# A change to a kernel

A Trainium2 kernel in raw Bass. Each change is traced through the code before it is run; then its result is given, and at the end why.

## The inputs

From the reference program:

~~~python
D_MODEL = 1024
BATCH = 1
SEQ = 256
DEPTH = 2
CHUNK = 64
Q_BLOCK = 2 * CHUNK
N_META = 16
HEAD_DIM = 64
ATT_W = D_MODEL // 2
ATT_HEADS = ATT_W // HEAD_DIM
CONV_W = D_MODEL // 4
CONV_K = 31
POOL_W = D_MODEL // 4
POOL_WINDOWS = (2, 4, 8, 16)
POOL_GROUPS = len(POOL_WINDOWS)
POOL_GROUP_W = POOL_W // POOL_GROUPS
N_BRANCH = 3
IN_W = 3 * ATT_W + ATT_HEADS + 2 * CONV_W + POOL_W + N_BRANCH * D_MODEL
D_FF = ((8 * D_MODEL // 3 + 127) // 128) * 128
N_EXPERTS = 8
TOP_K = 2
D_FF_EXPERT = 7 * D_MODEL // 2
N_DENSE = (DEPTH + 1) // 2
N_MOE = DEPTH // 2
NEG_INF = -1e30
kernel_name = "hybrid_fox_conformer_pool_moe_trunk"
_drawn_inputs = setup_inputs
def setup_inputs(seed: int = 0) -> dict:
    key = jax.random.key(seed)
    ks = iter(jax.random.split(key, 32))
    nrm = lambda shape, s: jax.random.normal(next(ks), shape, jnp.float32) * s
    gain = lambda shape: 1.0 + nrm(shape, 0.02)
    return {
        "x": nrm((BATCH, SEQ, D_MODEL), 1.0),
        "meta": nrm((N_META, D_MODEL), 1.0),
        "norm_mix": gain((DEPTH, D_MODEL)),
        "w_in": nrm((DEPTH, D_MODEL, IN_W), D_MODEL ** -0.5),
        "b_in": nrm((DEPTH, IN_W), 0.02),
        "q_norm": gain((DEPTH, HEAD_DIM)),
        "k_norm": gain((DEPTH, HEAD_DIM)),
        "w_attn_o": nrm((DEPTH, ATT_W, D_MODEL), ATT_W ** -0.5),
        "conv_w": nrm((DEPTH, CONV_K, CONV_W), CONV_K ** -0.5),
        "conv_b": nrm((DEPTH, CONV_W), 0.02),
        "conv_ln_g": gain((DEPTH, CONV_W)),
        "conv_ln_b": nrm((DEPTH, CONV_W), 0.02),
        "w_conv_o": nrm((DEPTH, CONV_W, D_MODEL), CONV_W ** -0.5),
        "pool_w": nrm((DEPTH, POOL_GROUPS, POOL_GROUP_W, POOL_GROUP_W), POOL_GROUP_W ** -0.5),
        "pool_scale": gain((DEPTH, POOL_W)),
        "w_pool_o": nrm((DEPTH, POOL_W, D_MODEL), POOL_W ** -0.5),
        "w_out": nrm((DEPTH, D_MODEL, D_MODEL), D_MODEL ** -0.5),
        "norm_ffn": gain((DEPTH, D_MODEL)),
        "w_ff_gate": nrm((N_DENSE, D_MODEL, D_FF), D_MODEL ** -0.5),
        "w_ff_up": nrm((N_DENSE, D_MODEL, D_FF), D_MODEL ** -0.5),
        "w_ff_down": nrm((N_DENSE, D_FF, D_MODEL), D_FF ** -0.5),
        "w_router": nrm((N_MOE, D_MODEL, N_EXPERTS), D_MODEL ** -0.5),
        "b_router": nrm((N_MOE, N_EXPERTS), 0.01),
        "w_e_gate": nrm((N_MOE, N_EXPERTS, D_MODEL, D_FF_EXPERT), D_MODEL ** -0.5),
        "w_e_up": nrm((N_MOE, N_EXPERTS, D_MODEL, D_FF_EXPERT), D_MODEL ** -0.5),
        "w_e_down": nrm((N_MOE, N_EXPERTS, D_FF_EXPERT, D_MODEL), D_FF_EXPERT ** -0.5),
    }
def setup_inputs(seed=0):
    import zlib
    import numpy as np
    out = dict(_drawn_inputs(seed))
    spreads = {}
    factors = {'q_norm': 4.259,
     'k_norm': 3.847,
     'pool_scale': 2.718,
     'conv_b': 3.209,
     'conv_ln_g': 3.131,
     'conv_ln_b': 4.129,
     'b_router': 2.857}
    for name, (base, spread) in spreads.items():
        noise = np.random.default_rng([zlib.crc32(name.encode()), seed]).standard_normal(out[name].shape)
        drawn = base * np.exp(spread * noise) if base else spread * noise
        out[name] = __import__('jax').numpy.asarray(drawn.astype(out[name].dtype))
    for name, factor in factors.items():
        out[name] = (out[name] * factor).astype(out[name].dtype)
    return out
~~~

## The kernel

This version passes the check below. Parts that the changes do not touch are left out, as marked.

~~~python
from contextlib import ExitStack
import numpy as np
import concourse.bass as bass
from concourse import mybir
ALU = mybir.AluOpType
ACT = mybir.ActivationFunctionType
F32 = mybir.dt.float32
F32R = mybir.dt.float32r
I32 = mybir.dt.int32
U32 = mybir.dt.uint32
AX_X = mybir.AxisListType.X
P = 128
BANK = 512
BANKS = 8
def trunk_program(nc, x, meta, norm_mix, w_in, b_in, q_norm, k_norm, w_attn_o, conv_w, conv_b, conv_ln_g,
                  conv_ln_b, w_conv_o, pool_w, pool_scale, w_pool_o, w_out, norm_ffn, w_ff_gate, w_ff_up,
                  w_ff_down, w_router, b_router, w_e_gate, w_e_up, w_e_down, out):
    _, SEQ, D = x.shape
    META = meta.shape[0]
    DEPTH, _, IN_W = w_in.shape
    HD = q_norm.shape[1]
    ATT_W = w_attn_o.shape[1]
    HEADS = ATT_W // HD
    TAPS, CONV_W = conv_w.shape[1:]
    GROUPS, GW = pool_w.shape[1:3]
    POOL_W = GROUPS * GW
    D_FF = w_ff_gate.shape[2]
    EXPERTS, D_FE = w_e_gate.shape[1], w_e_gate.shape[3]
    L = META + SEQ
    assert DEPTH == 2 and SEQ == 2 * P and META == 16 and 2 * HD == P and 2 * GW == P
    KD = D // P
    QT = ATT_W // P
    CT = CONV_W // P
    PT_ = POOL_W // P
    GT = 3 * KD
    FT = D_FF // P
# ... lines 37 to 45 left out
    TOK = [(0, META), (META, P), (META + P, P)]
    S_COL = {2: (0, L), 1: (L, META + P), 0: (L + META + P, META)}
    SW = L + META + P + META
# ... lines 49 to 59 left out
        for i, part in enumerate("qkv"):
# ... lines 61 to 76 left out
    RING = 3
# ... lines 78 to 85 left out
    ESEQ += [("d", FB - 1, h) for h in range(2)]
    EB = len(ESEQ)
    epos = {b: n for n, b in enumerate(ESEQ)}
    assert EB % RAW == 0 and EB % SPLIT == 0
# ... lines 90 to 111 stand in the diff
            order += [("gate", l, GATES_H + 2 * h + 1), ("pt", l, h), ("ptm", l, h)]
        order += [("yc", l, d) for d in range(KD)] + [("pv", l, HEADS - 1)]
        order += [("yp", l, d) for d in range(KD)] + [("ya", l, d) for d in range(KD)]
# ... lines 115 to 122 stand in the diff
    NU = len(order)
    F_PG, F_T, F_O = 2, 3, 3 + FB
    EF = F_O + 4
    U_PG, U_H, U_T, U_O = 2, 3, 4, 3 + 2 * FB
    EU = U_O + 4
    ctx = ExitStack()
    with ctx:
# ... lines 130 to 133 left out
        psum = [ctx.enter_context(nc.psum_tensor(f"bank{i}", [P, BANK], F32)) for i in range(BANKS)]
# ... lines 135 to 137 left out
        ident = sb("ident", [P, P])
        ones = sb("ones", [P, P])
        mean_ones = sb("mean_ones", [P, P])
        head_ones = sb("head_ones", [P, P])
        tri = sb("tri", [P, 3, L])
# ... lines 143 to 150 left out
        pw = sb("pw", [P, DEPTH, PT_, P])
# ... lines 152 to 158 left out
        ls = sb("ls", [P, 3 * HEADS])
        ftok = sb("ftok", [P, 3 * HEADS])
        frow = sb("frow", [HEADS, L])
# ... lines 162 to 180 left out
        def at(plan, name, shape, dt=F32, over=None):
# ... lines 182 to 187 left out
        top["mixers"] = top["ffn"] = base + 4 * RING * HB
        gates = at("mixers", "gates", [P, 3, KD, L])
        qkT = at("mixers", "qkT", [P, 2 * QT, L])
        fbm = at("mixers", "fbm", [P, HEADS, SW])
        mT = qkT
# ... lines 193 to 198 stand in the diff
        assert top["ffn"] <= top["mixers"]
        hn_hi = at("mixers", "hn_hi", [P, KD, L], F32R)
        hn_lo = at("mixers", "hn_lo", [P, KD, L], F32R)
        m_hi, m_lo = hn_hi, hn_lo
        vT = at("mixers", "vT", [P, QT, L])
# ... lines 204 to 216 left out
        hid = at("mixers", "hidden", [P, CT, L], over="cy")
# ... lines 218 to 227 left out
        rms = at("mixers", "rms", [P, 2, L])
        rstd = at("mixers", "rstd", [P, 2, L])
        silu = at("mixers", "silu", [P, 2, L])
# ... lines 231 to 252 left out
        s_par = [sem(f"params_loaded{l}") for l in range(DEPTH)]
# ... lines 254 to 256 left out
        block_high = sem("block_high_part")
        block_low = sem("block_low_part")
# ... lines 259 to 265 left out
        hid_high = sem("hidden_high_part")
        hid_ready = sem("hidden_ready")
        landed = [sem(f"expert_block_landed{i}") for i in range(RAW)]
        psum_ready = sem("psum_ready")
# ... lines 270 to 275 left out
        pool_step = sem("pool_step")
# ... lines 277 to 288 left out
        qk_sq = sem("qk_sq")
        qk_root = sem("qk_root")
        qk_ready = sem("qk_ready")
        fg_log = sem("forget_log")
        ls_ready = sem("log_sigmoid_ready")
# ... lines 294 to 300 left out
        silu_ready = sem("silu_ready")
# ... lines 302 to 312 left out
        e_full = sem("expert_unit_ready")
        e_taken = sem("expert_units_taken")
        hi_ready = sem("high_part_ready")
        lo_ready = sem("low_part_ready")
        split_used = sem("split_block_used")
        e_scalar = sem("expert_scalar_step")
        N_PAR = [15 + 4, 15 + 4 + 2]
        def tokens_of(l):
            return 0 if l == 0 else META
        class Splitter:
            def __init__(self, make):
                self.make, self.n = make, 0
            def before(self, name):
                while self.n < NB and splittable(self.n) < (unit[name] if name else NU):
                    self.make(self.n)
                    self.n += 1
# ... lines 329 to 332 left out
        def block_parts(name):
            n = index[name]
            _, _, k, c = blocks[n]
            return [w[:, n % SPLIT, 0:k * c].rearrange("p (k n) -> p k n", k=k) for w in (w_hi, w_lo)]
        C_MIX, C_FFN = 0, KD
        C_Q = 2 * KD
        C_K = C_Q + QT
        C_V = C_K + QT
# ... lines 341 to 350 left out
        def pcol(l, c):
            return par[:, 2 * l, c:c + 1]
# ... lines 353 to 364 left out
        for i in range(FT // 2):
            last_unit["ff_gate", i] = ("ffg", 2 * i + 1)
            last_unit["ff_up", i] = ("ffu", 2 * i + 1)
        KB = (FT + 3) // 4
        for half in range(2):
            last_unit["ff_down", half, KB - 1] = ("ffd", 4 * half + 3)
            for k in range(KB - 1):
# ... lines 372 to 378 stand in the diff
            return unit[last_unit[name]]
        def wait_used(eng, n):
            name = blocks[n][0]
            if name in down_used_at:
                eng.wait_ge(down_used, down_used_at[name])
            else:
                eng.wait_ge(psum_ready, unit[last_unit[name]] + 1)
        def free_unit(eng, name):
            n = unit[name]
            if n >= BANKS:
                eng.wait_ge(taken, n - BANKS + 1)
            return psum[n % BANKS]
        def ready_unit(eng, name):
            eng.wait_ge(psum_ready, unit[name] + 1)
            return psum[unit[name] % BANKS]
        def wait_taken(eng, name):
            eng.wait_ge(taken, unit[name] + 1)
# ... lines 396 to 411 left out
        class Steps:
            def __init__(self, eng, semaphore):
                self.eng, self.semaphore, self.n = eng, semaphore, 0
# ... lines 415 to 418 left out
            def settle(self, n=None):
                self.eng.wait_ge(self.semaphore, self.n if n is None else n)
        def load_params(eng, l):
            r = rows[:, 2 * l, :]
            for at, src in ((C_MIX, norm_mix[l]), (C_FFN, norm_ffn[l]), (C_Q, b_in[l, 0:COL_F]),
                            (C_CONV, b_in[l, COL_CONV:IN_W]), (C_CB, conv_b[l]), (C_LG, conv_ln_g[l]),
                            (C_LB, conv_ln_b[l]), (C_PS, pool_scale[l])):
                v = src.rearrange("(r p) -> r p", p=P)
                eng.dma_start(r[at:at + v.shape[0], :], v).then_inc(s_par[l], 16)
            for at, src in ((C_QN, q_norm), (C_KN, k_norm)):
                for b in range(2):
                    eng.dma_start(r[at:at + 1, b * HD:(b + 1) * HD], src[l:l + 1, :]).then_inc(s_par[l], 16)
            eng.dma_start(rows[0:NT, 2 * l + 1, :], conv_w[l].rearrange("k (c p) -> (k c) p", p=P)).then_inc(s_par[l], 16)
            eng.dma_start(bf_bc[:, l, :], b_in[l:l + 1, COL_F:COL_CONV].broadcast_to([P, HEADS])).then_inc(s_par[l], 16)
            eng.dma_start(wf[:, l], w_in[l][:, COL_F:COL_CONV].rearrange("(k p) n -> p k n", p=P)).then_inc(s_par[l], 16)
            eng.wait_ge(pw_zeroed, 1)
            for g in range(GROUPS):
                b = GW * (g % 2)
                eng.dma_start(pw[b:b + GW, l, g // 2, b:b + GW], pool_w[l, g]).then_inc(s_par[l], 16)
        block = ctx.enter_context(nc.Block())
        @block.sync
        def _(sp):
            sp.dma_start(xload, x[0].rearrange("(j p) n -> p j n", p=P)).then_inc(s_x, 16)
            sp.dma_start(mload, meta).then_inc(s_x, 16)
            for n, (name, src, k, cols_) in enumerate(blocks):
                if n >= RING:
                    sp.wait_ge(block_low, n - RING + 1)
                dst = block_shape(raw, n % RING, n).rearrange("p (k n) -> p k n", k=k)
                sp.dma_start(dst, src).then_inc(slot_full[n % RING], 16)
                if n == 2 * RING:
                    for l in range(1, DEPTH):
                        load_params(sp, l)
                    sp.dma_start(wr[:, :, :], w_router[0].rearrange("(k p) n -> p k n", p=P)).then_inc(s_par[1], 16)
                    sp.dma_start(br_bc[:, :], b_router.broadcast_to([P, EXPERTS])).then_inc(s_par[1], 16)
            def expert_block(e, b):
                kind, i, h = ESEQ[b]
                if kind == "d":
                    r = (2 * i + h) * 2 * P
                    src = w_e_down[0][bass.ds(e, 1), r:r + 2 * P, :].rearrange("a (k p) n -> p (a k) n", p=P)
                else:
                    w, r = (w_e_gate if kind == "g" else w_e_up), h * D // 2
                    src = w[0][bass.ds(e, 1), r:r + D // 2, i * BANK:(i + 1) * BANK].rearrange("a (k p) n -> p (a k) n", p=P)
                dst = raw[:, b % RAW, :].rearrange("p (k n) -> p k n", k=2 if kind == "d" else 4)
                sp.dma_start(dst, src).then_inc(landed[b % RAW], 16)
            for b in range(RAW):
                if b < RING:
                    sp.wait_ge(block_low, max(n for n in range(NB) if n % RING == b) + 1)
# ... lines 466 to 490 left out
        def _(pool):
# ... lines 492 to 506 left out
            def low_part(n):
                pool.wait_ge(block_high, n + 1)
                pool.tensor_tensor(block_shape(w_lo, n % SPLIT, n), block_shape(raw, n % RING, n),
                                   block_shape(w_hi, n % SPLIT, n).bitcast(F32), ALU.subtract).then_inc(block_low, 1)
            split = Splitter(low_part)
            for l in range(DEPTH):
                if l > 0:
                    split.before(("norm", l))
                    pool.wait_ge(psum_ready, unit["norm", l] + 1)
                steps.did(pool.memset(psa[:, :, 0:PAD_P], 0.0))
                steps.did(pool.memset(psb[:, :, 0:PAD_P], 0.0))
                split.before(("pool", l, PT_ - 1))
                wait_taken(pool, ("pool", l, PT_ - 1))
                def shifted(dst, src, n, tiles):
# ... lines 521 to 530 stand in the diff
                    steps.settle()
                    steps.did(pool.tensor_scalar(poolo[b:b + GW, c, PAD_P:], total[b:b + GW, c, 2 * PAD_P:], 1.0 / w, None, ALU.mult))
                    if l == 0 and g == 0:
# ... lines 534 to 539 stand in the diff
                split.before(("fbc", l, HEADS - 1))
                wait_taken(pool, ("fbc", l, HEADS - 1))
                steps.did(pool.tensor_copy(fbm[:, :, S_COL[1][0]:S_COL[1][0] + S_COL[1][1]], fbm[:, :, 0:S_COL[1][1]]))
                steps.settle()
                steps.did(pool.tensor_copy(fbm[0:META, :, S_COL[0][0]:S_COL[0][0] + META], fbm[0:META, :, 0:META]))
# ... lines 545 to 554 left out
        def _(pe):
            def need(name):
                pe.wait_ge(block_low, index[name] + 1)
            def project(name, w, c0, rhs, kts, t0=0):
                bank = free_unit(pe, name)
                for kt in range(kts):
                    x_h, x_l = rhs(kt)
                    for n, (w_part, x) in enumerate(((w[0], x_h), (w[0], x_l), (w[1], x_h))):
                        mm = nc.tensor.matmul(bank[:, t0:L], w_part[:, kt, c0:c0 + P], x, start=(kt == 0 and n == 0), stop=(kt == kts - 1 and n == 2))
                mm.then_inc(psum_ready, 1)
            def projects(part, l, first, last, rhs, t0=0):
                for i in range(first, last):
                    if i % 2 == 0:
                        need((part, l, i // 2))
                    project((part, l, i), block_parts((part, l, i // 2)), i % 2 * P, rhs[0] if i == first else rhs[1], KD, t0)
            def norm_sum(name, k):
                bank = free_unit(pe, name)
                for kt in range(KD):
                    pe.wait_ge(sq_ready, k * KD + kt + 1)
                    mm = nc.tensor.matmul(bank[:, 0:L], ones[:, :], sq[:, kt, :], start=(kt == 0), stop=(kt == KD - 1))
# ... lines 575 to 585 left out
            def turn_params(l):
                pe.wait_ge(s_par[l], 16 * N_PAR[l])
                for n, height in ((2 * l, NA), (2 * l + 1, NT)):
                    bank = free_unit(pe, ("param", n))
                    nc.tensor.transpose(bank[:, 0:height], rows[0:height, n, :], ident[0:height, 0:height]).then_inc(psum_ready, 1)
            for l in range(DEPTH):
# ... lines 592 to 595 left out
                def normed(kt):
                    return hn_hi[:, kt, :], hn_lo[:, kt, :]
                def wait_normed(kt):
                    pe.wait_ge(hn_ready, 2 * l * KD + kt + 1)
                    return normed(kt)
                projects("conv", l, 0, 2 * CT, (wait_normed, normed))
# ... lines 602 to 607 stand in the diff
                    mm = nc.tensor.matmul(bank[:, 0:L], mean_ones[:, :], cy[:, c, :], start=(c == 0), stop=(c == CT - 1))
# ... lines 609 to 615 stand in the diff
                    mm = nc.tensor.matmul(bank[:, 0:L], mean_ones[:, :], csq[:, c, :], start=(c == 0), stop=(c == CT - 1))
                mm.then_inc(psum_ready, 1)
                for c in range(PT_):
# ... lines 619 to 628 stand in the diff
                        mm = nc.tensor.matmul(bank[0:n, j * HEADS:(j + 1) * HEADS], hn[:, kt, a:a + n], wf[:, l, kt, :],
                                              start=(kt == 0), stop=(kt == KD - 1))
                mm.then_inc(psum_ready, 1)
                for j, (a, n) in enumerate(TOK):
                    bank = free_unit(pe, ("vtok", l, j))
                    wait_taken(pe, ("v", l, QT - 1))
                    for i in range(QT):
                        tr = nc.tensor.transpose(bank[0:n, i * P:(i + 1) * P], vT[:, i, a:a + n], ident[:, :])
                    tr.then_inc(psum_ready, 1)
# ... lines 638 to 667 stand in the diff
                    if h == 0:
                        pe.wait_ge(qk_ready, (l + 1) * 2 * QT)
                    for j in score_tiles(l):
                        a, n = TOK[j]
                        c0, keys = S_COL[j]
                        mm = nc.tensor.matmul(bank[0:n, c0:c0 + keys], qkT[b:b + HD, i, a:a + n], qkT[b:b + HD, QT + i, 0:keys],
                                              start=True, stop=True)
                    mm.then_inc(psum_ready, 1)
# ... lines 676 to 722 left out
                    return mixed(kt)
                projects("out", l, 0, KD, (wait_mixed, mixed), t0)
                if l == 0:
                    norm_sum(("norm", "ffn"), 1)
# ... lines 727 to 737 stand in the diff
                            need(("ff_down", half, k))
                            w = block_parts(("ff_down", half, k))
                            ks = min(4, FT - 4 * k)
                            for d in range(4):
                                if k == 0:
                                    banks.append(free_unit(pe, ("ffd", 4 * half + d)))
                                for kt in range(ks):
# ... lines 745 to 747 left out
                                    for n, (w_part, x) in enumerate(((w[0], hid_hi), (w[0], hid_lo), (w[1], hid_hi))):
                                        mm = nc.tensor.matmul(banks[d][:, 0:L], w_part[:, kt, d * P:(d + 1) * P], x[:, f, :],
# ... lines 750 to 765 left out
            for j in range(2):
                a = TOK[j + 1][0]
                for kt in range(KD):
                    mm = nc.tensor.matmul(bank[:, j * EXPERTS:(j + 1) * EXPERTS], hT[:, kt, a:a + P], wrg[:, kt, :],
# ... lines 770 to 773 left out
            for c, terms in enumerate((((strict, 0),), ((ones[:, :], 0), (strict, 1)), ((ones[:, :], 0), (ones[:, :], 1)))):
                if c == 2:
                    mm.then_inc(split_used, SPLIT)
                for n, (lhs, j) in enumerate(terms):
                    mm = nc.tensor.matmul(bank[:, c * EXPERTS:(c + 1) * EXPERTS], lhs, mask[:, j, 0:EXPERTS],
# ... lines 779 to 784 left out
            def split_matmuls(bank, terms, w_h, w_l, first, last):
                n, total = 0, 3 * len(terms)
                for which in range(2):
                    for x_h, x_l, k, c in terms:
                        for lhs in ((x_h, x_l), (x_h,))[which]:
                            w = (w_h, w_l)[which]
                            mm = nc.tensor.matmul(bank[:, :], lhs, w[:, k, c:c + BANK], start=(first and n == 0), stop=(last and n == total - 1))
                            n += 1
                return mm
            with pe.Fori(0, jobs) as job:
# ... lines 795 to 798 left out
                for u in range(2):
                    bank = psum[4 + u]
                    for d in range(4):
                        kt = 4 * u + d
                        for j in range(2):
                            mm = nc.tensor.matmul(bank[:, d * P:(d + 1) * P], xs[:, j, kt * P:(kt + 1) * P],
# ... lines 805 to 820 left out
                def down(i):
                    wait_etaken(pe, job, U_T + 2 * i)
                    for h in range(2):
                        b = epos["d", i, h]
                        block_split(b)
                        for half in range(2):
                            terms = [(act_hi[:, f * P:(f + 1) * P], act_lo[:, f * P:(f + 1) * P], f - 2 * h, half * BANK)
                                     for f in range(2 * h, 2 * h + 2)]
                            mm = split_matmuls(psum[6 + half], terms, weight_rows(w_hi, b), weight_rows(w_lo, b),
# ... lines 830 to 848 left out
                    nc.tensor.matmul(psum[4 + u % 2][:, :], pgT[:, j * P:(j + 1) * P], ytok[:, half * BANK:(half + 1) * BANK],
                                     start=True, stop=True).then_inc(e_full, 1)
        @block.scalar
        def _(act_e):
            a_ = nc.scalar.activation
            steps = Steps(act_e, act_step)
            load_params(act_e, 0)
            def high_part(n):
                act_e.wait_ge(slot_full[n % RING], 16 * (n // RING + 1))
                if n >= SPLIT:
                    wait_used(act_e, n - SPLIT)
                a_(block_shape(w_hi, n % SPLIT, n), block_shape(raw, n % RING, n), ACT.Copy).then_inc(block_high, 1)
            split = Splitter(high_part)
            def high_normed(n):
                for kt in range(KD):
                    act_e.wait_ge(hn_raw, n * KD + kt + 1)
                    a_(hn_hi[:, kt, :], hn[:, kt, :], ACT.Copy).then_inc(hn_high, 1)
            def root(n):
                split.before((("norm", 0), ("norm", "ffn"), ("norm", 1))[n])
                wait_taken(act_e, (("norm", 0), ("norm", "ffn"), ("norm", 1))[n])
                a_(rms[:, 0, :], rms[:, 0, :], ACT.Sqrt).then_inc(root_ready, 1)
            def squares(n):
                for kt in range(KD):
                    split.before(residual(n, kt))
                    wait_taken(act_e, residual(n, kt))
                    a_(sq[:, kt, :], hT[:, kt, :], ACT.Square).then_inc(sq_ready, 1)
            for l in range(DEPTH):
# ... lines 876 to 879 left out
                for c in range(CT):
                    split.before(("conv", l, CT + c))
                    wait_taken(act_e, ("conv", l, CT + c))
                    a_(conv_in[:, CT + c, :], conv_in[:, CT + c, :], ACT.Sigmoid).then_inc(glu_gate, 1)
# ... lines 884 to 890 stand in the diff
                    a_(csq[:, c, :], cy[:, c, :], ACT.Square).then_inc(centred_sq, 1)
                split.before(("var", l))
                wait_taken(act_e, ("var", l))
                a_(rms[:, 1, :], rms[:, 1, :], ACT.Sqrt).then_inc(ln_root, 1)
                for c in range(CT):
# ... lines 896 to 905 stand in the diff
                steps.settle()
# ... lines 907 to 912 stand in the diff
                    bank = ready_unit(act_e, ("pv", l, h))
                    a_(att_hi[b:b + HD, h // 2, t0:], bank[b:b + HD, t0:L], ACT.Copy).then_inc(att_high, 1)
                for h in range(HEADS):
                    s = sc[:, h % 2, :]
                    split.before(("s", l, h))
                    for n, j in enumerate(score_tiles(l)):
                        m, (c0, keys) = TOK[j][1], S_COL[j]
                        act_e.wait_ge(max_ready, scored(l, h, n) + 1)
                        a_(s[0:m, c0:c0 + keys], s[0:m, c0:c0 + keys], ACT.Exp, bias=nmax[0:m, h % 2, j:j + 1],
                           accum_out=rsum[0:m, h % 2, j:j + 1]).then_inc(exp_ready, 1)
                    act_e.wait_ge(rinv_ready, l * HEADS + h + 1)
# ... lines 924 to 930 left out
                wait_taken(act_e, ("gate", l, GT - 1))
                for b in (1, 2, 0):
                    for d in range(0, KD, 4):
                        g = gates[:, b, d:d + 4, t0:]
                        a_(g, g, ACT.Sigmoid).then_inc(gate_ready, 1)
                high_values(HEADS - 1)
                for d in range(KD):
                    split.before(("ya", l, d))
                    act_e.wait_ge(m_raw, l * KD + d + 1)
                    a_(m_hi[:, d, t0:], mT[:, d, t0:], ACT.Copy).then_inc(m_high, 1)
                if l == 0:
# ... lines 942 to 956 stand in the diff
                if j > 0:
                    act_e.wait_ge(ss_ready, j)
                a_(tok_sq, hacc[:, j, :], ACT.Square, accum_out=ss[:, j:j + 1]).then_inc(ss_ready, 1)
            act_e.wait_ge(sms_ready, 1)
            a_(srt[:, :], sms[:, :], ACT.Sqrt).then_inc(srt_ready, 1)
            act_e.wait_ge(gap_ready, 1)
            a_(pexp[:, :], gap[:, :], ACT.Exp).then_inc(pexp_ready, 1)
            act_e.wait_ge(routed, 3)
            jobs = act_e.value_load(n_jobs[0:1, 0:1], min_val=EXPERTS, max_val=MAX_JOBS)
            with act_e.Fori(0, jobs) as job:
                split = [0]
                def high_parts(upto):
                    for b in range(split[0], min(upto + 1, EB)):
                        act_e.wait_ge(landed[b % RAW], job * (16 * (EB // RAW)) + 16 * (b // RAW + 1))
# ... lines 971 to 992 left out
        def _(dve):
# ... lines 994 to 996 left out
            def frees(name, instruction, count=1):
                assert unit[name] == freed[0], (name, freed[0])
                freed[0] += count
                instruction.then_inc(taken, count)
# ... lines 1001 to 1024 left out
                    frees(("param", n), v.tensor_copy(par[:, n, 0:height], bank[:, 0:height]))
# ... lines 1026 to 1042 left out
            for l in range(DEPTH):
# ... lines 1044 to 1067 left out
                                ins.then_inc(conv_done, 1)
                per = -(-TAPS // (2 * QT - 1))
                for i in range(2 * QT):
                    name = ("qk"[i // QT], l, i % QT)
# ... lines 1072 to 1086 stand in the diff
                steps.did(v.reciprocal(rstd[:, 1, :], rms[:, 1, :]))
                steps.settle()
                for c in range(CT):
                    v.scalar_tensor_tensor(cy[:, c, :], cy[:, c, :], pcol(l, C_LG + c), rstd[:, 1, :], ALU.mult, ALU.mult).then_inc(ln_scaled, 1)
# ... lines 1091 to 1095 left out
                for c in range(PT_):
                    v.tensor_tensor(pool_lo[:, c, :], poolo[:, c, :], pool_hi[:, c, :].bitcast(F32), ALU.subtract).then_inc(pool_split, 1)
                for c in range(CT):
                    dve.wait_ge(conv_act, 2 * (l * CT + c + 1))
# ... lines 1100 to 1106 stand in the diff
                    steps.did(v.reciprocal(rstd[:, i % 2, :], silu[:, i % 2, :]))
                    steps.settle()
                    v.scalar_tensor_tensor(qkT[:, i, :], qkT[:, i, :], qgain[:, i // QT:i // QT + 1], rstd[:, i % 2, :],
                                           ALU.mult, ALU.mult).then_inc(qk_ready, 1)
                def take_gate(g):
                    bank = ready_unit(dve, ("gate", l, g))
                    frees(("gate", l, g), v.tensor_scalar(gates[:, g // KD, g % KD, t0:], bank[:, t0:L], pcol(l, C_GATE + g), None, ALU.add))
# ... lines 1114 to 1117 left out
                for j, (_, n) in enumerate(TOK):
                    bank = ready_unit(dve, ("vtok", l, j))
                    if j == 0:
                        dve.wait_ge(pool_mix, (l + 1) * PT_)
# ... lines 1122 to 1146 stand in the diff
                for h in range(HEADS):
                    bank = ready_unit(dve, ("s", l, h))
                    tiles = score_tiles(l)
                    for j in tiles:
# ... lines 1151 to 1185 left out
                for d in range(KD):
                    gated("ya", 0, 2, d)
                    wait_taken(dve, ("ya", l, d))
                    v.tensor_tensor(mT[:, d, t0:], gates[:, 0, d, t0:], gates[:, 1, d, t0:], ALU.add).then_inc(m_raw, 1)
# ... lines 1190 to 1192 left out
                for d in range(KD):
                    bank = ready_unit(dve, ("out", l, d))
                    frees(("out", l, d), v.tensor_tensor(hT[:, d, t0:], bank[:, t0:L], hT[:, d, t0:], ALU.add))
                if l == 0:
                    norm(("norm", "ffn"), 1, 0, C_FFN)
                    def low_hidden(f):
# ... lines 1199 to 1211 stand in the diff
                        frees(("ffd", d), v.tensor_tensor(hT[:, d, :], bank[:, 0:L], hT[:, d, :], ALU.add))
            steps.did(v.tensor_tensor(wrg[:, :, :], wr[:, :, :],
                                      par[:, 2 * (DEPTH - 1), C_FFN:C_FFN + KD].unsqueeze(2).broadcast_to([P, KD, EXPERTS]), ALU.mult))
            v.tensor_copy(lg[:, :, :], pos[:, :, 0:8]).then_inc(wrg_ready, 1)
# ... lines 1216 to 1222 left out
            v.tensor_scalar(sms[:, :], ss[:, :], 1.0 / D, EPS_RMS, ALU.mult, ALU.add).then_inc(sms_ready, 1)
# ... lines 1224 to 1343 left out
~~~

## The check

Each version is built for the chip and then run in the instruction-level simulator with its race detector on. The run must end, and the outputs must be finite and agree with the reference within bounds. A version can fail by a data race, a semaphore race, a deadlock, NaN or inf, wrong values, a read of memory that it has not written, or a refusal by the build. The simulator fills memory that was never written with NaN and refuses most reads of bytes that still belong to an earlier tile. The race detector takes semaphore waits and drains, with what follows from them, as order. Queue order serves between TensorE's matmuls and transposes, except in the row-tile case below; on another engine it does not order a compute instruction's write after an earlier compute instruction's read, whatever the distance. It also counts as data races, when nothing orders them, two engines on one PSUM bank and 32-partition quadrant, reads included; two matmuls from different row tiles of one tiling mode into one bank and quadrant; and two Pool instructions in which different Q7 cores both read or both write the same 16 partitions, the cores being counted from each operand's start partition. A wait on an engine's compute instruction covers its earlier compute instructions. Most reads of SBUF or PSUM bytes last written under another tensor's name are refused, padding included.

## Change 1, to the kernel above

~~~diff
--- before.py
+++ after.py
@@ -90,22 +90,23 @@
     MAX_JOBS = EXPERTS + 2 * SEQ // (P + 1)
     TABLE = MAX_JOBS + 1
     order = []
-    GATES_F, GATES_H = 5, GT - 2 * HEADS
+    GATES_F, GATES_H = 2, GT - 2 * HEADS
+    QK_AFTER = [(0, 1), (2,), (3,), (4,), (5,), (6,), (7,), ()]
+    assert 2 * QT == 8 == GATES_H
     for kt in range(KD):
         order.append(("x", kt))
     for l in range(DEPTH):
         order += [("norm", l)] + ([("param", 0), ("param", 1)] if l == 0 else [])
         order += [("conv", l, i) for i in range(2 * CT)] + [("pool", l, i) for i in range(PT_)]
         order += [("q", l, i) for i in range(QT)] + [("k", l, i) for i in range(QT)]
-        order += [("mean", l)] + ([("param", 2), ("param", 3)] if l == 0 else [])
-        order += [("v", l, i) for i in range(QT)]
+        order += [("v", l, 0), ("mean", l)] + ([("param", 2), ("param", 3)] if l == 0 else [])
+        order += [("v", l, i) for i in range(1, QT)]
         order += [("var", l)] + [("mix", l, i) for i in range(PT_)]
-        order += [("qk_ms", l, i) for i in range(2 * QT)]
         order += [("fg", l)] + [("vtok", l, j) for j in range(3)]
-        order += [("gate", l, g) for g in range(GATES_F)]
-        order += [("ftok", l), ("frow", l)] + [("gate", l, GATES_F)]
-        order += [("fbc", l, h) for h in range(HEADS)]
-        order += [("gate", l, g) for g in range(GATES_F + 1, GATES_H)]
+        for g in range(GATES_H):
+            order += [("gate", l, g)] + [("qk_ms", l, i) for i in QK_AFTER[g]]
+            order += [("ftok", l), ("frow", l)] if g == GATES_F else []
+            order += [("fbc", l, h) for h in range(HEADS)] if g == GATES_F + 1 else []
         for h in range(HEADS):
             order += [("s", l, h), ("gate", l, GATES_H + 2 * h)]
             order += [("pv", l, h - 1)] if h else []
@@ -115,8 +116,8 @@
         order += [("out", l, d) for d in range(KD)]
         if l == 0:
             order += [("norm", "ffn")]
-            for f in range(FT):
-                order += [("ffg", f), ("ffu", f)]
+            for f in range(0, FT, 2):
+                order += [("ffg", f), ("ffg", f + 1), ("ffu", f), ("ffu", f + 1)]
             order += [("ffd", d) for d in range(KD)]
     order += [("htok", n) for n in range(4)] + [("logit",), ("pos",)]
     unit = {name: n for n, name in enumerate(order)}
@@ -193,6 +194,7 @@
         hn = at("mixers", "hn", [P, KD, L], over="gates")
         load_at = at("mixers", "loaded", [P, 3 * D], over="fbm")
         xload = load_at[:, 0:2 * D].rearrange("p (j n) -> p j n", j=2)
+        qk_squares = gates[:, 2, :, :]
         mload = load_at[0:META, 2 * D:3 * D]
         hid_hi = at("ffn", "hid_hi", [P, FT, L], F32R)
         hid_lo = at("ffn", "hid_lo", [P, FT, L], F32R)
@@ -372,7 +374,7 @@
                 down_used_at["ff_down", half, k] = half * (KB - 1) + k + 1
         def splittable(n):
             if n < SPLIT:
-                return unit["x", KD - 1] + 0.5
+                return unit["x", (KD // 2, KD - 1, KD - 1)[n]] + 0.5
             name = blocks[n - SPLIT][0]
             if name in down_used_at:
                 return unit["ffd", 4 * name[1]] - 1 + (name[2] + 1) / (KB + 1)
@@ -521,10 +523,13 @@
                     steps.settle()
                     steps.did(pool.tensor_tensor(dst[:, tiles, PAD_P:], src[:, tiles, PAD_P:],
                                                  src[:, tiles, PAD_P - n:PAD_P + L - n], ALU.add))
+                split.before(("q", l, 0))
                 shifted(psa, ppad, 1, slice(0, 2))
                 shifted(psb, psa, 2, slice(0, 2))
+                split.before(("q", l, 2))
                 shifted(psa, psb, 4, slice(1, 2))
                 shifted(psb, psa, 8, slice(1, 2))
+                split.before(("k", l, 0))
                 for g in range(GROUPS):
                     b, c, w = GW * (g % 2), g // 2, 2 ** (g + 1)
                     total = (psa, psb)[g % 2]
@@ -534,6 +539,8 @@
                         pool.wait_ge(rcnt_ready, 1)
                     steps.did(pool.tensor_tensor(poolo[b:b + GW, c, 0:PAD_P], total[b:b + GW, c, PAD_P:2 * PAD_P],
                                                  rcnt[b:b + GW, c, :], ALU.mult))
+                    if g % 2:
+                        split.before((("k", l, 2), ("v", l, 0))[g // 2])
                 steps.settle()
                 for c in range(PT_):
                     pool.tensor_tensor(poolo[:, c, :], poolo[:, c, :], ppad[:, c, PAD_P:], ALU.subtract).then_inc(pool_mix, 1)
@@ -602,6 +609,7 @@
                 projects("pool", l, 0, PT_, (normed, normed))
                 for part in "qk":
                     projects(part, l, 0, QT, (normed, normed))
+                projects("v", l, 0, 1, (normed, normed))
                 bank = free_unit(pe, ("mean", l))
                 for c in range(CT):
                     pe.wait_ge(conv_done, l * CT + c + 1)
@@ -609,7 +617,7 @@
                 mm.then_inc(psum_ready, 1)
                 if l == 0:
                     turn_params(1)
-                projects("v", l, 0, QT, (normed, normed))
+                projects("v", l, 1, QT, (normed, normed))
                 bank = free_unit(pe, ("var", l))
                 for c in range(CT):
                     pe.wait_ge(centred_sq, l * CT + c + 1)
@@ -619,10 +627,6 @@
                     bank = free_unit(pe, ("mix", l, c))
                     pe.wait_ge(pool_mix, l * PT_ + c + 1)
                     nc.tensor.matmul(bank[:, 0:L], pw[:, l, c, :], poolo[:, c, :], start=True, stop=True).then_inc(psum_ready, 1)
-                for i in range(2 * QT):
-                    bank = free_unit(pe, ("qk_ms", l, i))
-                    pe.wait_ge(qk_sq, l * 2 * QT + i + 1)
-                    nc.tensor.matmul(bank[:, 0:L], head_ones[:, :], fbm[:, i, 0:L], start=True, stop=True).then_inc(psum_ready, 1)
                 bank = free_unit(pe, ("fg", l))
                 for j, (a, n) in enumerate(TOK):
                     for kt in range(KD):
@@ -638,30 +642,33 @@
                 def gate_tile(g):
                     rhs = lambda kt: (hn_hi[:, kt, t0:], hn_lo[:, kt, t0:])
                     projects("gate", l, g, g + 1, (rhs, rhs), t0)
-                for g in range(GATES_F):
+                for g in range(GATES_H):
                     gate_tile(g)
-                pe.wait_ge(ls_ready, l + 1)
-                bank = free_unit(pe, ("ftok", l))
-                for j, (a, n) in enumerate(TOK):
-                    for i in range(j + 1):
-                        m = TOK[i][1]
-                        mm = nc.tensor.matmul(bank[0:n, j * HEADS:(j + 1) * HEADS], tri[0:m, i, a:a + n],
-                                              ls[0:m, i * HEADS:(i + 1) * HEADS], start=(i == 0), stop=(i == j))
-                mm.then_inc(psum_ready, 1)
-                bank = free_unit(pe, ("frow", l))
-                for i, (a, n) in enumerate(TOK):
-                    mm = nc.tensor.matmul(bank[0:HEADS, 0:L], ls[0:n, i * HEADS:(i + 1) * HEADS], tri[0:n, i, :],
-                                          start=(i == 0), stop=(i == 2))
-                mm.then_inc(psum_ready, 1)
-                gate_tile(GATES_F)
-                for h in range(HEADS):
-                    bank = free_unit(pe, ("fbc", l, h))
-                    if h == 0:
-                        wait_taken(pe, ("frow", l))
-                    nc.tensor.matmul(bank[:, 0:L], ident[0:HEADS, h:h + 1].broadcast_to([HEADS, P]), frow[:, :],
-                                     start=True, stop=True).then_inc(psum_ready, 1)
-                for g in range(GATES_F + 1, GATES_H):
-                    gate_tile(g)
+                    for i in QK_AFTER[g]:
+                        bank = free_unit(pe, ("qk_ms", l, i))
+                        pe.wait_ge(qk_sq, l * 2 * QT + i + 1)
+                        nc.tensor.matmul(bank[:, 0:L], head_ones[:, :], qk_squares[:, i, :], start=True, stop=True).then_inc(psum_ready, 1)
+                    if g == GATES_F:
+                        pe.wait_ge(ls_ready, l + 1)
+                        bank = free_unit(pe, ("ftok", l))
+                        for j, (a, n) in enumerate(TOK):
+                            for i in range(j + 1):
+                                m = TOK[i][1]
+                                mm = nc.tensor.matmul(bank[0:n, j * HEADS:(j + 1) * HEADS], tri[0:m, i, a:a + n],
+                                                      ls[0:m, i * HEADS:(i + 1) * HEADS], start=(i == 0), stop=(i == j))
+                        mm.then_inc(psum_ready, 1)
+                        bank = free_unit(pe, ("frow", l))
+                        for i, (a, n) in enumerate(TOK):
+                            mm = nc.tensor.matmul(bank[0:HEADS, 0:L], ls[0:n, i * HEADS:(i + 1) * HEADS], tri[0:n, i, :],
+                                                  start=(i == 0), stop=(i == 2))
+                        mm.then_inc(psum_ready, 1)
+                    if g == GATES_F + 1:
+                        for h in range(HEADS):
+                            bank = free_unit(pe, ("fbc", l, h))
+                            if h == 0:
+                                wait_taken(pe, ("frow", l))
+                            nc.tensor.matmul(bank[:, 0:L], ident[0:HEADS, h:h + 1].broadcast_to([HEADS, P]), frow[:, :],
+                                             start=True, stop=True).then_inc(psum_ready, 1)
                 def scores(h):
                     b, i = HD * (h % 2), h // 2
                     bank = free_unit(pe, ("s", l, h))
@@ -727,11 +734,11 @@
                     def ffn_normed(kt):
                         pe.wait_ge(hn_ready, KD + kt + 1)
                         return normed(kt)
-                    for f in range(FT):
+                    for i in range(FT // 2):
                         for part, name in (("ff_gate", "ffg"), ("ff_up", "ffu")):
-                            if f % 2 == 0:
-                                need((part, f // 2))
-                            project((name, f), block_parts((part, f // 2)), f % 2 * P, ffn_normed if f == 0 else normed, KD)
+                            need((part, i))
+                            for f in (2 * i, 2 * i + 1):
+                                project((name, f), block_parts((part, i)), f % 2 * P, ffn_normed if (name, f) == ("ffg", 0) else normed, KD)
                     for half in range(2):
                         banks = []
                         for k in range(KB):
@@ -884,7 +891,7 @@
                 for i in range(2 * QT):
                     split.before(("qk"[i // QT], l, i % QT))
                     wait_taken(act_e, ("qk"[i // QT], l, i % QT))
-                    a_(fbm[:, i, 0:L], qkT[:, i, :], ACT.Square).then_inc(qk_sq, 1)
+                    a_(qk_squares[:, i, :], qkT[:, i, :], ACT.Square).then_inc(qk_sq, 1)
                 split.before(("mean", l))
                 wait_taken(act_e, ("mean", l))
                 for c in range(CT):
@@ -896,10 +903,6 @@
                     act_e.wait_ge(ln_scaled, l * CT + c + 1)
                     for dst in (conv_hi, csq):
                         a_(dst[:, c, :], cy[:, c, :], ACT.Silu, bias=pcol(l, C_LB + c)).then_inc(conv_act, 1)
-                for i in range(2 * QT):
-                    split.before(("qk_ms", l, i))
-                    wait_taken(act_e, ("qk_ms", l, i))
-                    a_(silu[:, i % 2, :], rms[:, i % 2, :], ACT.Sqrt).then_inc(qk_root, 1)
                 split.before(("fg", l))
                 wait_taken(act_e, ("fg", l))
                 steps.did(a_(fga[:, :], fg[:, :], ACT.Abs))
@@ -907,6 +910,10 @@
                 steps.did(a_(fge[:, :], fga[:, :], ACT.Exp, scale=-1.0))
                 steps.settle()
                 a_(fgl[:, :], fge[:, :], ACT.Ln, bias=ones[:, 0:1]).then_inc(fg_log, 1)
+                for i in range(2 * QT):
+                    split.before(("qk_ms", l, i))
+                    wait_taken(act_e, ("qk_ms", l, i))
+                    a_(silu[:, i % 2, :], rms[:, i % 2, :], ACT.Sqrt).then_inc(qk_root, 1)
                 def high_values(h):
                     b = HD * (h % 2)
                     split.before(("pv", l, h))
@@ -942,15 +949,17 @@
                     squares(1)
                     root(1)
                     high_normed(1)
-                    for f in range(FT):
-                        split.before(("ffg", f))
-                        bank = ready_unit(act_e, ("ffg", f))
-                        if f >= 2:
-                            wait_taken(act_e, ("ffu", f - 2))
-                        a_(silu[:, f % 2, :], bank[:, 0:L], ACT.Silu).then_inc(silu_ready, 1)
-                        split.before(("ffu", f))
-                        wait_taken(act_e, ("ffu", f))
-                        a_(hid_hi[:, f, :], hid[:, f % 2, :], ACT.Copy).then_inc(hid_high, 1)
+                    for i in range(FT // 2):
+                        for f in (2 * i, 2 * i + 1):
+                            split.before(("ffg", f))
+                            bank = ready_unit(act_e, ("ffg", f))
+                            if f >= 2:
+                                wait_taken(act_e, ("ffu", f - 2))
+                            a_(silu[:, f % 2, :], bank[:, 0:L], ACT.Silu).then_inc(silu_ready, 1)
+                        for f in (2 * i, 2 * i + 1):
+                            split.before(("ffu", f))
+                            wait_taken(act_e, ("ffu", f))
+                            a_(hid_hi[:, f, :], hid[:, f % 2, :], ACT.Copy).then_inc(hid_high, 1)
             split.before(None)
             for j in range(2):
                 wait_taken(act_e, ("htok", 2 * j + 1))
@@ -1072,15 +1081,18 @@
                     bank = ready_unit(dve, name)
                     frees(name, v.tensor_scalar(qkT[:, i, :], bank[:, 0:L], pcol(l, C_Q + i), None, ALU.add))
                     taps(i * per, per)
+                def take_v(i):
+                    bank = ready_unit(dve, ("v", l, i))
+                    frees(("v", l, i), v.tensor_scalar(vT[:, i, :], bank[:, 0:L], pcol(l, C_V + i), None, ALU.add))
+                take_v(0)
                 bank = ready_unit(dve, ("mean", l))
                 dve.wait_ge(conv_done, (l + 1) * CT)
                 v.tensor_tensor(cy[:, 0, :], cy[:, 0, :], bank[:, 0:L], ALU.subtract)
                 frees(("mean", l), v.tensor_tensor(cy[:, 1, :], cy[:, 1, :], bank[:, 0:L], ALU.subtract))
                 if l == 0:
                     take_params(1)
-                for i in range(QT):
-                    bank = ready_unit(dve, ("v", l, i))
-                    frees(("v", l, i), v.tensor_scalar(vT[:, i, :], bank[:, 0:L], pcol(l, C_V + i), None, ALU.add))
+                for i in range(1, QT):
+                    take_v(i)
                 bank = ready_unit(dve, ("var", l))
                 frees(("var", l), v.tensor_scalar(rms[:, 1, :], bank[:, 0:L], EPS_LN, None, ALU.add))
                 dve.wait_ge(ln_root, l + 1)
@@ -1100,7 +1112,7 @@
                     v.tensor_tensor(conv_lo[:, c, :], csq[:, c, :], conv_hi[:, c, :].bitcast(F32), ALU.subtract).then_inc(conv_split, 1)
                 steps.did(v.tensor_scalar(qgain[:, 0:1], pcol(l, C_QN), float(HD) ** -0.5, None, ALU.mult))
                 steps.did(v.tensor_copy(qgain[:, 1:2], pcol(l, C_KN)))
-                for i in range(2 * QT):
+                def norm_qk(i):
                     bank = ready_unit(dve, ("qk_ms", l, i))
                     frees(("qk_ms", l, i), v.tensor_scalar(rms[:, i % 2, :], bank[:, 0:L], 1.0 / HD, EPS_RMS, ALU.mult, ALU.add))
                     dve.wait_ge(qk_root, l * 2 * QT + i + 1)
@@ -1122,25 +1134,26 @@
                     frees(("vtok", l, j), v.tensor_copy(vtok[0:n, j, :], bank[0:n, 0:ATT_W]))
                 dve.wait_ge(fg_log, l + 1)
                 v.scalar_tensor_tensor(ls[:, :], fg[:, :], 0.0, fgl[:, :], ALU.min, ALU.subtract).then_inc(ls_ready, 1)
-                for g in range(GATES_F):
-                    take_gate(g)
-                bank = ready_unit(dve, ("ftok", l))
-                v.tensor_copy(ftok[0:META, 0:HEADS], bank[0:META, 0:HEADS])
-                frees(("ftok", l), v.tensor_copy(ftok[:, HEADS:], bank[:, HEADS:3 * HEADS]))
-                bank = ready_unit(dve, ("frow", l))
-                frees(("frow", l), v.tensor_copy(frow[:, :], bank[0:HEADS, 0:L]))
-                take_gate(GATES_F)
-                for h in range(HEADS):
-                    bank = ready_unit(dve, ("fbc", l, h))
-                    frees(("fbc", l, h), v.tensor_copy(fbm[:, h, 0:L], bank[:, 0:L]))
                 def take_values(h):
                     b = HD * (h % 2)
                     bank = ready_unit(dve, ("pv", l, h))
                     dve.wait_ge(att_high, l * HEADS + h + 1)
                     frees(("pv", l, h), v.tensor_tensor(att_lo[b:b + HD, h // 2, t0:], bank[b:b + HD, t0:L],
                                                         att_hi[b:b + HD, h // 2, t0:].bitcast(F32), ALU.subtract))
-                for g in range(GATES_F + 1, GATES_H):
+                for g in range(GATES_H):
                     take_gate(g)
+                    for i in QK_AFTER[g]:
+                        norm_qk(i)
+                    if g == GATES_F:
+                        bank = ready_unit(dve, ("ftok", l))
+                        v.tensor_copy(ftok[0:META, 0:HEADS], bank[0:META, 0:HEADS])
+                        frees(("ftok", l), v.tensor_copy(ftok[:, HEADS:], bank[:, HEADS:3 * HEADS]))
+                        bank = ready_unit(dve, ("frow", l))
+                        frees(("frow", l), v.tensor_copy(frow[:, :], bank[0:HEADS, 0:L]))
+                    if g == GATES_F + 1:
+                        for h in range(HEADS):
+                            bank = ready_unit(dve, ("fbc", l, h))
+                            frees(("fbc", l, h), v.tensor_copy(fbm[:, h, 0:L], bank[:, 0:L]))
                 dve.wait_ge(fbm_ready, (l + 1) * 3)
                 dve.wait_ge(conv_split, (l + 1) * CT)
                 dve.wait_ge(pool_split, (l + 1) * PT_)
@@ -1199,13 +1212,14 @@
                         dve.wait_ge(hid_high, f + 1)
                         v.tensor_tensor(hid_lo[:, f, :], hid[:, f % 2, :], hid_hi[:, f, :].bitcast(F32), ALU.subtract).then_inc(hid_ready, 1)
                     for f in range(FT):
-                        dve.wait_ge(silu_ready, f + 1)
+                        dve.wait_ge(silu_ready, (f // 2 + 1) * 2)
                         bank = ready_unit(dve, ("ffu", f))
                         if f > 0:
                             low_hidden(f - 1)
                         if f > 1:
                             dve.wait_ge(hid_ready, f - 1)
-                        frees(("ffg", f), v.tensor_tensor(hid[:, f % 2, :], bank[:, 0:L], silu[:, f % 2, :], ALU.mult), 2)
+                        frees(("ffg", f) if f % 2 == 0 else ("ffu", f),
+                              v.tensor_tensor(hid[:, f % 2, :], bank[:, 0:L], silu[:, f % 2, :], ALU.mult), 3 if f % 2 == 0 else 1)
                     low_hidden(FT - 1)
                     for d in range(KD):
                         bank = ready_unit(dve, ("ffd", d))
~~~

### Trace

1. Hunks in order.
- `order`: `GATES_F` 5→2; `qk_ms` units interleaved after gates by `QK_AFTER`; `("v",l,0)` before `mean`; FFN order becomes ffg f, ffg f+1, ffu f, ffu f+1.
- `qk_squares = gates[:, 2, :, :]`: new home of the q/k squares, formerly `fbm[:, i, 0:L]`.
- `splittable`: block 0 splits after `("x", 4)`.
- Pool: extra `split.before` calls around `shifted` and the group loop.
- PE: v0 earlier; `qk_ms`, `ftok`, `frow`, `fbc` inside the gate loop; FFN projections paired.
- ACT: squares into `qk_squares`; qk Sqrt loop moved after `fg_log`; FFN paired.
- DVE: `take_v`, `norm_qk`, gate loop; `silu_ready` wait and `frees` counts 3/1.

2. Constants. KD=8, QT=4, HEADS=8, GT=24, GATES_H=24−16=8, so the new assert holds. L=272, FT=2816/128=22, even. `(KD // 2, KD - 1, KD - 1)[n]` needs SPLIT ≤ 3; the definition of SPLIT is left out.

3. Does the DVE free units in the new order? After `k` 3: v0, mean, params, v1..3, var, mix, fg, vtok, then per g: gate g, `QK_AFTER[g]`, ftok/frow at g=2, fbc at g=3. PE and DVE loops both follow this. `norm_qk` and `take_gate` are now definitions only; the `fg` take lies in left-out lines before `vtok`, its place in `order`. The `frees` assert holds.

4. FFN `frees`. Units of pair i start at B+4i. f=0: name ffg0 = B, count 3 (ffg0, ffg1, ffu0), freed B+3. f=1: name ffu1 = B+3, count 1, freed B+4 = ffg2. Last: f=21, ffu21 = B+43. ffg1's bank is released by the f=0 multiply, which waits `silu_ready >= 2`, so ACT has finished reading it. Closed by that wait.

5. FFN cycle? ACT: silu0, silu1, wait ffu0 taken, hid_hi0, wait ffu1 taken, hid_hi1. DVE f=1 runs `low_hidden(0)` (`hid_high >= 1`), met after f=0. ACT silu2 waits ffu0 taken (B+3, met), silu3 waits ffu1 taken (B+4). DVE f=2 waits `silu_ready >= 4`, `hid_high >= 2`, `hid_ready >= 1`; each is reachable. Overwrite of `hid[:,0]` at f=2 follows ACT's read through `hid_high >= 2` and DVE's own read through `hid_ready >= 1`. PE ffg of pair 2 (B+8) needs taken ≥ B+1. `last_unit["ff_gate", i] = ("ffg", 2i+1)` matches the new order. No cycle.

6. Gate-loop cycle? ACT reaches the Sqrt loop after `fg_log`, which needs only fg taken. Sqrt i waits `qk_ms` i taken; DVE `norm_qk(i)` frees first, then waits `qk_root >= i+1`. `split.before(("qk_ms", l, i))` issues high parts whose previous user's last unit is below that unit, which PE reaches earlier. With SPLIT=3, before qk_ms0 ACT has split up to gate block 1 (three past v block 0/1 users), and gate block 2 becomes splittable after earlier units; PE needs block 1 at gate 2, block 2 at gate 4. Pool's `split.before(("fbc", l, 7))` covers low parts through the user gate1 (gate block 3). No deadlock shows.

7. `rms`/`silu` slots. DVE write of `rms[:, i%2]` follows ACT's Sqrt i−2 read through `qk_root >= i` waited in `norm_qk(i-1)`. ACT write of `silu[:, i%2]` follows the reciprocal of i−2 through `wait_taken(qk_ms i)`. As before the move.

8. The new name: what else lives in `gates[:, 2]`? `gates` is `[P,3,8,272]` fp32, 8704 B per branch; branch 2 is bytes 17408..26112. `hn = at("mixers", "hn", [P, KD, L], over="gates")` is 8704 B. The body of `at` is left out. Placed at the start of `gates`, `hn` covers branch 0 only and misses branch 2. The squares are written by ACT and read by PE under the name `gates`, so no name refusal arises.

9. Branch 2 against `take_gate(g)` for g=16..23, which writes `gates[:, 2, g % 8]`. The DVE take waits `psum_ready` of gate 16+, after all `qk_ms` matmuls on PE (last one after gate 6); a wait covers earlier PE instructions. ACT's writes precede those matmuls by `qk_sq`. Layer 1: ACT's squares wait `q`/`k` taken of layer 1, a DVE instruction later than the layer-0 reads of `gates` in `gated`, and PE's layer-0 reads are behind `psum_ready`. Closed. The ffn-plan tensors `hid_hi`/`hid_lo` (2×23936 B) overlay `gates`; their last readers are ffd matmuls, before `q` of layer 1 on PE.

10. What did the moved block carry? Formerly all `qk_ms` units came before `fg`; now `fg` precedes them, and gate 0 is no longer separated from `fg` by anything new. PE's `fg` matmuls read `hn`. `take_gate(0)` writes `gates[:,0,0]` over `hn` after `psum_ready` of gate 0, later than `fg` on PE. Closed. ACT's read of `hn` in `high_normed` and DVE's low part precede `hn_ready`, which PE waited.

11. `fbm`. It no longer holds squares; DVE's fbc copies write `fbm[:, h, 0:L]` behind `psum_ready` of fbc, later than layer-0 `x` transposes reading `xload`. One hazard removed. Pool's copies wait fbc 7 taken as before.

12. `qkT` write in `norm_qk(i)` against ACT's Square read: chain `qk_sq` → PE matmul → `psum_ready` → DVE. Scores wait `qk_ready >= 8(l+1)`; `norm_qk(7)` runs after gate 6 is taken, before `("s", l, 0)`. `qgain` is written on DVE with `steps.did` and settled inside `norm_qk`.

13. `ftok`/`frow`. PE waits `ls_ready >= l+1` after gate 2 and qk_ms3. DVE raises it before the gate loop, after `fg_log`. ACT now reaches `fg_log` without the Sqrt loop ahead. `free_unit` for ftok needs the unit 8 back (vtok2/gate0 region) taken, reachable.

14. Pool's new `split.before`. Each issues `low_part(n)` with `splittable(n) < unit[name]`, waiting `block_high >= n+1`. Could ACT's high part depend on `pool_mix`? The latest name is `("v", l, 0)`: blocks whose earlier user ends by k3. ACT issues them at `split.before(("mean", l))` at the latest, after squares that wait only q/k takes. PE's k3 needs low parts issued at the earlier calls. `mean` needs `conv_done` from DVE taps, not Pool. No cycle. Low parts touch `w_lo`/`raw`, not `psa`/`psb`; `steps.settle()` counts only `steps.did` instructions and still orders the shifts.

15. Previously, PE's `k` and `v` blocks needed low parts that Pool issued before fbc; with earlier issue this only relaxes. `take_v(0)` writes `vT[:,0]` earlier; in layer 1 the layer-0 transposes reading `vT` precede it on PE. Whether another tensor overlays `vT` is in left-out lines.

16. `splittable(0)` = unit x4 + 0.5: ACT issues `high_part(0)` before the x5 wait; it waits only `slot_full`, and n < SPLIT needs no reuse wait.

17. Weighing. Unit order, free counts and waits agree on all engines; no cycle appeared. The riskiest new access is the reuse of `gates[:, 2]` for squares, closed against `take_gate(16..23)` by `ready_unit(dve, ("gate", l, g))` and against earlier readers by `wait_taken(act_e, ("qk"[i // QT], l, i % QT))`. Open points rest on unseen overlays and SPLIT. The forecast is a pass.

Verdict before the run: it passes the check (chance of passing: 77 in 100).

### Result

The version failed with a data race.

~~~text
RaceCondition: Serialization hazard (Pool instruction with Q7 core 0 reading SBUF partitions 64-79 then Pool instruction with Q7 core 4 reading SBUF partitions 64-79): the earlier instruction is Pool instruction #35 and engine Pool is only synchronized with Pool instructions through #33 when the current instruction issues; two Q7 cores both reading, or both writing, the same 16 SBUF partitions at the same time can corrupt data and hang the Pool engine (seen on trn2 hardware). Make the Pool engine wait for the earlier instruction's completion before it issues the current one.
Earlier instruction:
I-872 :  PL TensorTensor out=[dt.float32@poolo_70_set+34816:[[544, 64], [1, 16]]] in=[dt.float32@psb_64_set+36880:[[576, 64], [1, 16]], dt.float32@rcnt_set+2048:[[32, 64], [1, 16]]] op=AluOpType.mult  update:S[pool_step]++1
Current instruction:
I-874 :  PL TensorTensor wait:S[block_high_part]>=9 out=[dt.float32r@w_lo_set+4096:[[6144, 128], [1, 2048]]] in=[dt.float32@raw_49_set+4096:[[14336, 128], [1, 2048]], dt.float32@w_hi_set+4096:[[6144, 128], [1, 2048]]] op=AluOpType.subtract  update:S[block_low_part]++1
~~~

## Trying a fix

I-872, Pool #35, is the g = 1 product with `rcnt`. Its b is 64, so Q7 core 0 reads and writes partitions 64-79. I-874 is `low_part(8)`, as `block_high_part>=9` shows; it starts at partition 0, so core 4 reads and writes the same 16. The `steps.settle()` opening g = 1 covers only Pool #33, the last step of g = 0. The added `split.before((("k", l, 2), ("v", l, 0))[g // 2])` then issues the low part with only `block_high` awaited, which ACT raises. A wait on `pool_step` must stand between them. The same line at g = 3 has the same slip. The added calls before the group loop follow 128-partition adds, whose cores match. One `steps.settle()` inside `if g % 2:` mends both places and leaves the earlier splits in position.

~~~diff
--- before.py
+++ after.py
@@ -541,4 +541,5 @@
                                                  rcnt[b:b + GW, c, :], ALU.mult))
                     if g % 2:
+                        steps.settle()
                         split.before((("k", l, 2), ("v", l, 0))[g // 2])
                 steps.settle()
~~~

The settle waits for the last counted step of g = 1 or g = 3, covering both of its products before any low part. A low part followed by g = 2 uses matching cores, and the settle opening g = 3 covers g = 2 and that low part before it. The wait counts increments already issued on Pool, so it adds no cycle and no count. What remains is a second fault that this one hid, in the reordered gates or the FFN; a pass is more likely. Chance of passing: 85 in 100.

The patched version passed the check.

The run confirms that the one `steps.settle()` suffices; the patched version was not run on a chip. It cures the fault: where a low part is due, that low part now waits for the product. Where none is due, the added wait orders nothing new, because the `steps.settle()` that opens the next trip or follows the loop comes next on Pool. The g = 3 place was not tested alone. Of the added calls said to "follow 128-partition adds", `split.before(("q", l, 0))` stands before every `shifted` call, after the full-partition `memset` lines.

## Why change 1 failed

The rule comes from the check's description and the message: two Pool instructions with no completion wait or explicit drain between them may not have different Q7 cores, counted from each operand's start partition, both read or both write the same 16 partitions. In the passing kernel a `steps.settle()` always followed this multiply, at the next trip or after the loop. The message reports corruption and hangs on trn2.

The trace in hindsight. Step 14 went wrong. It visited the right lines but tested them for deadlock and shared buffers, and closed with "Low parts touch `w_lo`/`raw`, not `psa`/`psb`; `steps.settle()` counts only `steps.did` instructions and still orders the shifts." It took disjoint tensors to be enough between neighbouring Pool instructions, and did not look at the instruction just before each inserted `low_part`.

The printed code showed the pair: `b = GW * (g % 2)` is 64 on exactly the trips where `if g % 2:` fires, and the multiply on `poolo[b:b + GW, c, 0:PAD_P]` stands directly before the call. The other three new calls follow operands that start at partition 0. The patched version leaves those three as they were, and it passed.

Step 17 inherited the miss and named `gates[:, 2]` as the riskiest access. The counts in steps 2, 4, 8, 9 and 13 recount correctly, and the message's 6144 = 3·2048 agrees with SPLIT = 3. Step 6 undercounts without changing its conclusion: `v` 3 precedes `qk_ms` 0, so gate block 2 is already split by then, and gate 3 precedes `fbc` 7, so Pool's call there reaches gate block 4, not 3.

To carry over. When a change inserts a Pool instruction among others, compare its operands with those of each Pool instruction before or after it that no completion wait or explicit drain separates from it, inputs against inputs and outputs against outputs, even when the tensors are disjoint. Where the start partitions of such a pair put different Q7 cores on the same 16 partitions, this check needs a wait or an explicit drain that covers the earlier Pool instruction's completion between them.
